# A change to a kernel

A Trainium2 kernel in raw Bass. Each change is traced through the code before it is run; then its result is given, and at the end why.

## The inputs

From the reference program:

~~~python
D_MODEL = 1024
BATCH = 1
SEQ = 256
DEPTH = 2
DEC_BATCH = 8
DEC_SEQ = 1
PAST_LEN = 1024
PAGE_SIZE = 128
N_A_LAYERS = DEPTH // 2
N_B_LAYERS = DEPTH - N_A_LAYERS
CHUNK = 128
GATE_WIDTH = 2 * D_MODEL
N_GATE_GROUPS = 8
GROUP_WIDTH = GATE_WIDTH // N_GATE_GROUPS
HEAD_DIM = 128
N_HEADS = D_MODEL // HEAD_DIM
ROT_DIM = HEAD_DIM // 4
ROPE_THETA = 500000.0
MOBA_BLOCK = 256
MOBA_TOPK = 3
Q_BLOCK = 64
N_EXPERT_GROUPS = 4
EXPERTS_PER_GROUP = 4
N_EXPERTS = N_EXPERT_GROUPS * EXPERTS_PER_GROUP
EXPERT_TOPK = 2
EXPERT_FF = D_MODEL // 2
EPS = 1e-6
kernel_name = 'hybrid_gmlp_moba_hmoe_step'
~~~

The reference program's inputs, by name, type and shape:

~~~text
x_prompt: float32 [1, 256, 1024]
x_sample: float32 [8, 1, 1024]
cache_k: float32 [80, 128, 8, 128]
cache_v: float32 [80, 128, 8, 128]
page_table: int32 [8, 8]
a_norm_g: float32 [1, 1024]
a_w_in: float32 [1, 1024, 4096]
a_ln_g: float32 [1, 2048]
a_ln_b: float32 [1, 2048]
a_w_s: float32 [1, 8, 128, 128]
a_b_s: float32 [1, 8, 128]
a_w_out: float32 [1, 2048, 1024]
kv_norm_g: float32 [1024]
w_kv: float32 [1024, 2048]
k_norm_g: float32 [128]
b_norm_g: float32 [1, 1024]
b_w_q: float32 [1, 1024, 1024]
q_norm_g: float32 [1, 128]
b_w_o: float32 [1, 1024, 1024]
moe_norm_g: float32 [2, 1024]
moe_w_rg: float32 [2, 1024, 4]
moe_b_rg: float32 [2, 4]
moe_w_re: float32 [2, 1024, 16]
moe_b_re: float32 [2, 16]
moe_w_gate: float32 [2, 16, 1024, 512]
moe_w_up: float32 [2, 16, 1024, 512]
moe_w_down: float32 [2, 16, 512, 1024]
~~~

## The kernel

This version passes the check below. Parts that the changes do not touch are left out, as marked.

~~~python
from contextlib import ExitStack
import concourse.bass as bass
from concourse import mybir
F32, I32 = mybir.dt.float32, mybir.dt.int32
ACT, ALU, AX = mybir.ActivationFunctionType, mybir.AluOpType, mybir.AxisListType
P = 128
D = 1024
KT = D // P
NP_TOK, NS = 256, 8
T = NP_TOK + NS
TILES = [(0, P), (P, P), (2 * P, NS)]
GW = 2 * D
# ... lines 13 to 20 left out
NE, NPAIR, EF = 16, 8, 512
FT = EF // P
NGRP, EPG = 4, 4
NPAGE, PAGE, NBLK = 8, 128, 4
CAP = 64
# ... lines 26 to 55 left out
    half = ROT // 2
# ... lines 57 to 96 left out
def program(nc, a, o):
    ctx = ExitStack()
    with ctx:
# ... lines 100 to 110 left out
        ident, ones, earlier = const("ident"), const("ones"), const("earlier")
# ... lines 112 to 157 left out
        hot = region(14700, 2, 3, 2 * CAP)
# ... lines 159 to 165 left out
        hg = region(12600, 2, KT, P)
        sg = region(9352, EF)
        he = region(9864, EF)
        heT = region(10376, FT, P)
# ... lines 170 to 187 left out
        heD = region(2376, FT, T)
# ... lines 189 to 218 left out
        PB = [ctx.enter_context(nc.psum_tensor(f"bank{i}", [P, 512], F32)) for i in range(8)]
# ... lines 220 to 229 left out
        def v_bank(j):
            return PB[V_BANKS[j]] if j < V_FIRST else PB[j % 2]
        def u_bank(j):
            return PB[j % 4]
        def y_bank(i, j):
            last_pair = isinstance(i, int) and i == NPAIR - 1
# ... lines 236 to 247 stand in the diff
            for s in range(first, first + slots):
                filled[s] += each * times
        def expert_stages(l):
            for name, first in (("gate", GATE0), ("up", UP0), ("down", DOWN0)):
                stage(f"{name}0_{l}", first[l])
            stage(f"gate_odd{l}", GATE_ODD[l], times=NPAIR // 2)
            stage(f"gate_even{l}", GATE_EVEN[l], times=NPAIR // 2 - 1)
# ... lines 255 to 261 stand in the diff
        expert_stages(0)
        def stage_at(name, slots, each=16):
            before[name] = list(filled)
            for s in slots:
                filled[s] += each
        for name in ("w_0", "w_1", "K0", "K1", "V0", "K2", "V1", "K3", "w_2", "V2", "K4", "V3", "K5", "V4", "K6", "V5",
                     "K7", "V6", "V7"):
            n = int(name[1:].replace("_", ""))
            if name[0] == "w":
                stage_at(name, W_QKV[n])
            else:
                stage_at(name, (K_SLOT if name[0] == "K" else V_SLOT)[n], each=64)
        stage_at("w_o", W_O)
        expert_stages(1)
        full = [sem(f"full{s}") for s in range(8)]
        def arrived(eng, name, slot, nth=1, each=16):
            eng.wait_ge(full[slot], before[name][slot] + each * nth)
# ... lines 279 to 281 left out
        xn_made, xn_turned, v_first = sem("xn_made"), sem("xn_turned"), sem("v_first")
# ... lines 283 to 299 left out
        lgT_made, lg_out, hr_out, hr_kept = (sem(n) for n in ["lgT_made", "lg_out", "hr_out", "hr_kept"])
        h_stored = sem("h_stored")
        half_read, HALVES_FROM = v_turned, CT // 4
        cleared = ws_masked
        soft_in, soft_out, chose_made, rank_out, many_set, moe_done = (sem(n) for n in [
            "soft_in", "soft_out", "chose_made", "rank_out", "many_set", "moe_done"])
        hx_made, HX = x_kept, KT
        first_out, FIRST_OUT = xn_made, 3
        first_lo, first_hi, FIRST_HG = ss0_made, rms0_made, 2
        rows_lo, rows_hi, first_turned = eps_set, wr_made, ws_turned
        gate_out, up_out, down_out = (pair_of(n) for n in ["gate_out", "up_out", "down_out"])
        hot_made, owner_out, owner_made, turned, hg_lo, hg_hi = (pair_of(n) for n in [
            "hot_made", "owner_out", "owner_made", "turned", "hg_lo", "hg_hi"])
        gr_load = [[sem(f"gr_load{l}{b}") for b in range(2)] for l in L2]
        silu_made, he_made, heT_out, heT_made = (pair_of(n) for n in ["silu_made", "he_made", "heT_out", "heT_made"])
        dr_lo, dr_hi, sT_made, y_out, y_added = (pair_of(n) for n in [
            "dr_lo", "dr_hi", "sT_made", "y_out", "y_added"])
        sD_made, hD_made, yD_out, yD_added = silu_made, he_made, y_out, y_added
        gcol_out, gcol_made, gD_out, gb_made = dr_lo, sT_made, heT_out, heT_made
        vecD = dr_hi
# ... lines 320 to 336 left out
        def slot(s, k):
            return W[:, s, :].rearrange("p (k n) -> p k n", k=k)
        @block.sync
        def _(sp):
            for t in range(2):
                sp.dma_start(xr[:, t, :], a["x_prompt"][0, t * P:(t + 1) * P, :]).then_inc(x_load[t], 16)
            sp.dma_start(xr[0:NS, 2, :], a["x_sample"].rearrange("b s d -> (b s) d")).then_inc(x_load[2], 16)
            w_in = w_rows(a["a_w_in"][0], KT)
            sp.dma_start(slot(0, 2)[:, 0, :], w_in[:, 0, GW:2 * GW]).then_inc(v_first, 16)
            sp.dma_start(slot(0, 2)[:, 1, :], w_in[:, 1, GW:2 * GW]).then_inc(full[0], 16)
            for q in range(1, 4):
                sp.dma_start(slot(q, 2), w_in[:, 2 * q:2 * q + 2, GW:2 * GW]).then_inc(full[q], 16)
            for q in range(4):
                sp.dma_start(slot(4 + q, 2), w_in[:, 2 * q:2 * q + 2, 0:GW]).then_inc(full[4 + q], 16)
            w_out = a["a_w_out"][0].rearrange("(c p) n -> p c n", p=P)
            sp.wait_ge(v_out, CT)
            for q in range(4):
                sp.wait_ge(ln_load, 32 * (q + 1))
                sp.dma_start(slot(q, 4), w_out[:, 4 * q:4 * q + 4, :]).then_inc(full[q], 16)
            def experts(layer):
                gate = a["moe_w_gate"][layer].rearrange("e (p k) n -> e p k n", k=KT)
                up = a["moe_w_up"][layer].rearrange("e (p k) n -> e p k n", k=KT)
                down = a["moe_w_down"][layer].rearrange("e (f p) n -> e p f n", p=P)
                def load(i, first, weights, k):
                    for e in range(2):
                        sp.dma_start(slot(first + e, k), weights[bass.ds(2 * i + e, 1)].rearrange("e p k n -> (e p) k n"))\
                            .then_inc(full[first + e], 16)
                load(0, GATE0[layer], gate, KT)
                if layer == 1:
                    sp.wait_ge(s_made, 4 * NS)
                load(0, UP0[layer], up, KT)
                if layer == 0:
                    sp.wait_ge(a_out, KT)
                else:
                    sp.wait_ge(pv_out, NS)
                load(0, DOWN0[layer], down, FT)
                if layer == 1:
                    sp.wait_ge(wo_out, KT)
                load(1, GATE_ODD[layer], gate, KT)
                def load_part(i, first, weights, k, part):
                    for e in range(2):
                        src = weights[2 * i + e:2 * i + e + 1].rearrange("e p k n -> (e p) k n")
                        sp.dma_start(slot(first + e, k)[:, part * k // 2:(part + 1) * k // 2, :],
                                     src[:, part * k // 2:(part + 1) * k // 2, :]).then_inc(full[first + e], 16)
                sp.wait_ge(half_read, HALVES_FROM + 2 * layer + 1)
                load_part(1, UP[layer], up, KT, 0)
                sp.wait_ge(gate_out[layer], 1)
                load_part(1, UP[layer], up, KT, 1)
                sp.wait_ge(half_read, HALVES_FROM + 2 * layer + 2)
                load_part(1, DOWN[layer], down, FT, 0)
                sp.wait_ge(up_out[layer], 1)
                load_part(1, DOWN[layer], down, FT, 1)
                sp.wait_ge(down_out[layer], 1)
                def load_pair(i, gate_slot):
                    sp.wait_ge(gate_out[layer], i - 1)
                    load(i, gate_slot, gate, KT)
                    sp.wait_ge(up_out[layer], i)
# ... lines 394 to 402 stand in the diff
                return ap.rearrange("(k p) n -> p k n", k=KT)
            w_kv = w_blocks(a["w_kv"])
            w_of = [w_blocks(a["b_w_q"][0]), w_kv[:, :, 0:D], w_kv[:, :, D:2 * D]]
            def load_half(m, half):
                s = W_QKV[m][half]
                sp.dma_start(slot(s, KT), w_of[m][:, :, 512 * half:512 * (half + 1)]).then_inc(full[s], 16)
            def load_pages(pool, slots, s, part):
                for g in range(4 * part, 4 * part + 4):
                    page = sp.value_load(pages[0:1, s * NPAGE + g:s * NPAGE + g + 1],
                                         min_val=0, max_val=pool.shape[0] - 1)
                    sp.dma_start(W[:, slots[s][part], (g % 4) * D:(g % 4 + 1) * D],
                                 pool[bass.ds(page, 1)].rearrange("a p h d -> (a p) (h d)"))\
                        .then_inc(full[slots[s][part]], 16)
            def load_k(s, part):
                load_pages(a["cache_k"], K_SLOT, s, part)
            def load_v(s, part):
                load_pages(a["cache_v"], V_SLOT, s, part)
            def load_w_o(part):
# ... lines 421 to 430 stand in the diff
                    (s_made, 6, load_v, 1, 0), (pv_out, 1, load_v, 1, 1),
                    (pv_out, 1, load_k, 3, 0), (unit_out, 6, load_k, 3, 1),
                    (s_made, 8, load_half, 2, 0), (s_made, 10, load_half, 2, 1),
                    (pv_out, 2, load_v, 2, 0), (pv_out, 2, load_v, 2, 1),
                    (unit_out, 8, load_k, 4, 0), (s_made, 12, load_k, 4, 1),
                    (s_made, 14, load_v, 3, 0), (pv_out, 3, load_v, 3, 1),
                    (pv_out, 3, load_k, 5, 0), (s_made, 16, load_k, 5, 1),
                    (unit_out, 10, load_v, 4, 0), (s_made, 18, load_v, 4, 1),
                    (pv_out, 4, load_k, 6, 0), (pv_out, 4, load_k, 6, 1),
                    (unit_out, 12, load_v, 5, 0), (s_made, 20, load_v, 5, 1),
                    (s_made, 22, load_k, 7, 0), (pv_out, 5, load_k, 7, 1),
# ... lines 442 to 444 left out
                sp.wait_ge(ready, n)
                if load in (load_half, load_k, load_v):
                    load(which, part)
                elif load is load_w_o:
                    load(part)
            sp.wait_ge(pv_out, NS - 1)
            experts(1)
            for t, (t0, n) in enumerate(TILES):
                sp.wait_ge(yr_made, t + 1)
                sp.wait_ge(yr_late, t + 1)
                dst = o["y_prompt"][0, t0:t0 + n, :] if t < 2 else o["y_sample"].rearrange("b s d -> (b s) d")
                sp.dma_start(dst, yr[0:n, t, :]).then_inc(y_stored, 16)
            sp.wait_ge(y_stored, 16 * 3)
            sp.wait_ge(stored, 16 * 4)
            sp.wait_ge(k_stored, 16 * 5)
        @block.gpsimd
        def _(pool):
            arrived(pool, "v", 0)
# ... lines 463 to 499 left out
            def moe(l):
# ... lines 501 to 516 left out
                with pool.If(flag <= LIMIT):
                    for i in range(2, NPAIR):
# ... lines 519 to 540 left out
        def _(act):
# ... lines 542 to 592 left out
            def moe(l, then):
# ... lines 594 to 607 left out
                def copy_hg(i, b):
                    act.wait_ge(turned[l], 2 * i - 1)
                    nc.scalar.activation(hg[:, b, 0:KT // 2, :], PB[0][:, :].rearrange("p (k s) -> p k s", s=P),
                                         ACT.Copy).then_inc(hg_lo[l], 1)
                load_table(ACT.Silu)
                act.wait_ge(first_out, FIRST_OUT + 2 * l + 1)
                nc.scalar.activation(gr[:, 0, 0:512], PB[0][:, :], ACT.Copy).then_inc(rows_lo, 1)
                act.wait_ge(first_turned, FIRST_OUT + 2 * l + 1)
                nc.scalar.activation(hg[:, 0, 0:KT // 2, :], PB[0][:, :].rearrange("p (k s) -> p k s", s=P), ACT.Copy)\
                    .then_inc(first_lo, 1)
# ... lines 618 to 638 stand in the diff
                    def all_tokens(i):
                        for c in range(2 * FT):
                            act.wait_ge(gD_out[l], i * (2 * FT) + c + 1)
                            wait_for(act, hD_made[l], i * (2 * FT) + c)
                            nc.scalar.activation(sgD, PB[c % 2][:, 0:T], ACT.Silu).then_inc(sD_made[l], 1)
                    all_tokens(0)
                    with act.Fori(1, NPAIR) as i:
# ... lines 646 to 715 left out
            for s in range(1, NS + 1):
# ... lines 717 to 732 left out
                elif s == 3:
                    keep_values(8)
                elif s == 4:
# ... lines 736 to 771 left out
        def _(pe):
            mm, tr = nc.tensor.matmul, nc.tensor.transpose
# ... lines 774 to 814 left out
            def turn_mixing():
# ... lines 816 to 823 left out
                mm(PB[2][0:NS, 0:NG], ones[0:1, 0:NS], wsr[0:1, :, 0], start=True, stop=True).then_inc(ws_turned, 1)
            def turn_v(j):
# ... lines 826 to 833 left out
                for t, (t0, n) in enumerate(TILES):
                    last = tr(PB[4 + t][0:n, (j % 4) * P:(j % 4 + 1) * P], vT[:, j, t0:t0 + n], ident)
                if j % 4 == 3:
                    last.then_inc(v_turned, 1)
            def mix(g):
# ... lines 839 to 843 left out
                for i in range(2):
                    for t, (t0, n) in enumerate(TILES):
                        to = PB[4 + g % 2][:, (2 * i + t) * P:(2 * i + t + 1) * P] if t < 2 else \
                            PB[6 + g % 2][:, i * NS:(i + 1) * NS]
                        last = mm(to, vr[0:n, t, (2 * g + i) * P:(2 * g + i + 1) * P],
                                  wsT[:, g, :] if t < 2 else d8[0:NS, g, :], start=True, stop=True)
                last.then_inc(mix_out, 1)
            def w_in_product(base, j, k, bank):
                return mm(bank[:, 0:T], slot(base + k // 2, 2)[:, k % 2, j * P:(j + 1) * P], hT[:, k, :],
                          start=(k == 0), stop=(k == KT - 1))
            for k in range(KT):
                h_ready(k)
                if k == 0:
                    pe.wait_ge(v_first, 16)
                elif k == 1 or k % 2 == 0:
                    arrived(pe, "v", k // 2)
# ... lines 860 to 875 left out
            for j in range(CT):
                if j >= 4:
                    pe.wait_ge(u_gelu, j - 3)
                elif j >= 2:
# ... lines 880 to 882 left out
                for k in range(KT):
                    if j == 0 and k % 2 == 0:
                        arrived(pe, "u", 4 + k // 2)
# ... lines 886 to 892 left out
            for j in range(KT):
# ... lines 894 to 897 left out
                for c in range(CT):
                    if j == 0 and c % 2 == 0:
                        pe.wait_ge(um_made, c + 2)
                    if j == 0:
                        if c % 4 == 0:
                            arrived(pe, "wout", c // 4)
                    last = mm(PB[j % 2][:, 0:T], slot(c // 4, 4)[:, c % 4, j * P:(j + 1) * P], vT[:, c, :],
# ... lines 905 to 913 left out
            def keep_clock(n):
                for _ in range(n):
                    mm(PB[1][:, 0:P], ident, ident, start=True, stop=True)
            def turn_y(k):
                pe.wait_ge(moe_done, KT + k + 1)
                for t, (t0, n) in enumerate(TILES):
                    last = tr(PB[3 * (k // 4) + t][0:n, (k % 4) * P:(k % 4 + 1) * P], xT[:, k, t0:t0 + n], ident)
                if k % 4 == 3:
                    last.then_inc(y_turned, 1)
            def moe(l):
                def weights_of(i, odd, nth):
# ... lines 925 to 931 stand in the diff
                              ident[0:32 + NGRP + NE, 0:32 + NGRP + NE])
                last.then_inc(lg_out, 1)
                keep_clock(8)
                pe.wait_ge(chose_made, l + 1)
                ranks = PB[2][:, 256:256 + 3 * NE]
                mm(ranks, earlier, chose.rearrange("p t e -> p (t e)"), start=True, stop=False)
                mm(ranks[:, NE:3 * NE].rearrange("p (t e) -> p t e", t=2), ones,
                   bc(chose[:, 0:1, :], [P, 2, NE]), start=False, stop=False)
                mm(ranks[:, 2 * NE:3 * NE], ones, chose[:, 1, :], start=False, stop=True).then_inc(rank_out, 1)
                keep_clock(3)
                def first_rows():
                    pe.wait_ge(hr_kept, 6 * l + 6)
                    pe.wait_ge(hot_made[l], 1)
                    for half in range(2):
                        for t, (t0, n) in enumerate(TILES):
                            last = mm(PB[half][:, :], hot[0:n, 0, t, :], hr[0:n, t, 512 * half:512 * (half + 1)],
                                      start=(t == 0), stop=(t == 2))
                        last.then_inc(first_out, 1)
                    for half, kept in ((0, rows_lo), (1, rows_hi)):
                        pe.wait_ge(kept, FIRST_HG + l + 1)
                        for k in range(KT // 2):
                            last = tr(PB[half][:, k * P:(k + 1) * P], gr[:, 0, (4 * half + k) * P:(4 * half + k + 1) * P], ident)
                        last.then_inc(first_turned, 1)
                def owners(i, b):
                    pe.wait_ge(hot_made[l], max(i, 1) + 1 if isinstance(i, int) else i + 1)
                    if not (isinstance(i, int) and i == 1):
                        pe.wait_ge(owner_made[l], max(i, 1) if isinstance(i, int) else i)
                    for t in range(3):
                        last = mm(PB[7][:, 0:3], hot[:, b, t, :], marks[:, b, t, :], start=(t == 0), stop=(t == 2))
                    last.then_inc(owner_out[l], 1)
                def turn_rows(n, b):
                    pe.wait_ge(gr_load[l][b], 16 * (n + 1))
                    for half in range(2):
                        for k in range(KT // 2):
                            last = tr(PB[half][:, k * P:(k + 1) * P],
                                      gr[:, b, (4 * half + k) * P:(4 * half + k + 1) * P], ident)
                        last.then_inc(turned[l], 1)
# ... lines 969 to 972 left out
                with pe.If(flag <= LIMIT):
                    def scatter(i, blocks=range(KT)):
                        if blocks[0] == 0:
                            pe.wait_ge(dr_lo[l], i + 1)
                            pe.wait_ge(dr_hi[l], i + 1)
                            pe.wait_ge(sT_made[l], i + 1)
                        for j in blocks:
                            if isinstance(i, int) and i == NPAIR - 1:
                                if j >= 2:
                                    pe.wait_ge(moe_done, l * KT + j - 1)
                            elif j >= 4:
                                pe.wait_ge(y_added[l], i * KT + j - 3)
                            last = mm(y_bank(i, j)[:, 0:T], dr[:, j, :], sT, start=True, stop=True)
                            last.then_inc(y_out[l], 1)
                            if l == 0 and isinstance(i, int) and i == NPAIR - 1 and j >= 2:
                                sum_square(1, sqB, j - 2)
                            if l == 1 and isinstance(i, int) and i == NPAIR - 1 and j >= 2:
                                turn_y(j - 2)
                    def pair(i, odd, nth):
                        first, last_pair = (isinstance(i, int) and i == n for n in (0, NPAIR - 1))
                        if first:
                            pe.wait_ge(first_lo, FIRST_HG + l + 1)
                        else:
                            pe.wait_ge(hg_lo[l], i)
                            pe.wait_ge(hg_hi[l], i)
                        gate, up, down = weights_of(i, odd, nth)
                        for (base, name, fill), bank, out in ((gate, PB[2], gate_out), (up, PB[3], up_out)):
                            for e in range(2):
                                arrived(pe, name, base + e, fill)
                            if not first:
                                pe.wait_ge(he_made[l], i)
                            for k in range(KT):
                                if first and k == KT // 2:
                                    pe.wait_ge(first_hi, FIRST_HG + l + 1)
                                for e in range(2):
                                    last = mm(bank[64 * e:64 * e + 64, :], hg[:, int(odd), k, CAP * e:CAP * (e + 1)],
                                              slot(base + e, KT)[:, k, :], start=(k == 0), stop=(k == KT - 1))
# ... lines 1010 to 1012 left out
                            if not first:
                                scatter(i - 1, range(0, KT // 2) if out is gate_out else range(KT // 2, KT))
                        if first:
                            owners(0, 0)
                        pe.wait_ge(he_made[l], i + 1)
                        if not first:
                            pe.wait_ge(y_added[l], i * KT - 3)
                        for f in range(FT):
                            last = tr(PB[6][:, f * P:(f + 1) * P], he[:, f * P:(f + 1) * P], ident)
                        last.then_inc(heT_out[l], 1)
                        if not first:
                            pe.wait_ge(y_added[l], i * KT)
                        if first:
                            turn_rows(0, 1)
                        if not (isinstance(i, int) and i >= NPAIR - 2):
                            owners(i + 2, int(odd))
                        if not (first or last_pair):
                            turn_rows(nth - int(odd), 1 - int(odd))
                        for e in range(2):
                            arrived(pe, down[1], down[0] + e, down[2])
                        pe.wait_ge(heT_made[l], i + 1)
                        if not first:
                            pe.wait_ge(dr_lo[l], i)
                            pe.wait_ge(dr_hi[l], i)
                        for f in range(FT):
                            for half in range(2):
                                for e in range(2):
                                    last = mm(PB[4 + half][64 * e:64 * e + 64, :], heT[:, f, CAP * e:CAP * (e + 1)],
# ... lines 1041 to 1053 stand in the diff
                        sum_square(1, sqB, KT - 1)
                    else:
                        turn_y(KT - 2)
                        turn_y(KT - 1)
                with pe.Else():
                    pe.wait_ge(h_stored, 48 * (l + 1))
                    pe.wait_ge(gr_load[l][1], 16)
                    pe.wait_ge(first_lo, FIRST_HG + l + 1)
                    pe.wait_ge(first_hi, FIRST_HG + l + 1)
                    for k in range(KT):
                        if k >= 2:
                            pe.wait_ge(hg_hi[l], k - 1)
                        for t, (t0, n) in enumerate(TILES):
                            last = tr(PB[k % 2][:, t0:t0 + n], hr[0:n, t, k * P:(k + 1) * P], ident[0:n, 0:n])
                        last.then_inc(turned[l], 1)
                    pe.wait_ge(hg_hi[l], KT)
                    def all_tokens(i, odd, nth):
                        for e in range(2):
                            pe.wait_ge(gb_made[l], i * 2 + e + 1)
                            for t, (t0, n) in enumerate(TILES):
                                last = mm(PB[7][:, t0:t0 + n], gb[0:n, t, :], ident[0:n, 0:n], start=True, stop=True)
                            last.then_inc(gcol_out[l], 1)
                            gate, up, down = weights_of(i, odd, nth)
                            for first, name, fill in (gate, up, down):
                                arrived(pe, name, first + e, fill)
                            for f in range(FT):
                                c = e * FT + f
                                wait_for(pe, hD_made[l], i * (2 * FT) + (c - 1 if c >= 2 else 0))
                                for base, bank in ((gate[0], PB[f % 2]), (up[0], PB[2 + f % 2])):
                                    for k in range(KT):
                                        last = mm(bank[:, 0:T], slot(base + e, KT)[:, k, f * P:(f + 1) * P], hT[:, k, :],
                                                  start=(k == 0), stop=(k == KT - 1))
                                    if e == 1 and f == FT - 1 and base == gate[0]:
                                        last.then_inc(gate_out[l], 1)
                                last.then_inc(gD_out[l], 1)
                            pe.wait_ge(hD_made[l], i * (2 * FT) + (e + 1) * FT)
                            for j in range(KT):
                                c = e * KT + j
                                wait_for(pe, yD_added[l], i * (2 * KT) + (c - 1 if c >= 2 else 0))
                                for f in range(FT):
                                    last = mm(PB[4 + j % 2][:, 0:T], slot(down[0] + e, FT)[:, f, j * P:(j + 1) * P], heD[:, f, :],
                                              start=(f == 0), stop=(f == FT - 1))
                                last.then_inc(yD_out[l], 1)
                        pe.wait_ge(yD_out[l], i * (2 * KT) + 2 * KT)
                        if isinstance(i, int) and i == 0:
                            pe.sem_inc(half_read, 2)
                        pe.sem_inc(up_out[l], 1)
                        pe.sem_inc(down_out[l], 1)
                    all_tokens(0, False, None)
                    with pe.Fori(0, NPAIR // 2 - 1) as j:
                        all_tokens(2 * j + 1, True, j + 1)
                        all_tokens(2 * j + 2, False, j + 1)
                    all_tokens(NPAIR - 1, True, NPAIR // 2)
# ... lines 1107 to 1114 left out
            def sample_part(m, h, h_base, banks):
                for half in range(2):
                    arrived(pe, f"w_{m}", W_QKV[m][half])
                    for k in range(KT):
# ... lines 1119 to 1121 left out
                        last = mm(banks[half][32 * c:32 * c + 32, :], h[:, k, T - 32:T], slot(W_QKV[m][half], KT)[:, k, :],
                                  start=(k < 4), stop=(k >= 4), tile_position=(0, 32 * c))
                last.then_inc(part_out, 1)
            def sample_sum(m, banks):
                pe.wait_ge(part_kept, 2 * m + 2)
                for half in range(2):
                    last = mm(banks[half][0:NS, :], const("sum4"), parts[m][:, half, :], start=True, stop=True)
                last.then_inc(sum_out, 1)
            def project(u, ks):
                m, half, t = unit(u)
                if ks[0] == 0:
                    if 10 > u >= 2 and u != 9:
                        pe.wait_ge(unit_normed, u - 1)
                    elif u == 9:
                        pe.wait_ge(vs_kept, 2)
                    elif u >= 10:
                        pe.wait_ge(vr_kept, u - 9)
                    arrived(pe, f"w_{m}", W_QKV[m][half])
                h = hk if m else hq
                for k in ks:
                    last = mm(PB[u % 2][:, :], h[:, k, t * P:(t + 1) * P], slot(W_QKV[m][half], KT)[:, k, :],
# ... lines 1143 to 1146 left out
            def turn(u):
# ... lines 1148 to 1150 left out
                for h in range(4):
                    last = tr(PB[2][:, h * P:(h + 1) * P], rw[:, u % 2, h * HD:(h + 1) * HD], ident)
                last.then_inc(turn_out, 1)
            def queries(s, half):
                mm(PB[6 + half][:, :], bc(ident[0:NS, s:s + 1], [NS, P]), q_s[0:NS, 512 * half:512 * (half + 1)],
# ... lines 1156 to 1167 left out
            mm(PB[5][:, 0:H * NS], ones[0:NS, :], ownx[0:NS, :, :].rearrange("p h s -> p (h s)"), start=True, stop=True)\
# ... lines 1169 to 1175 left out
            def prompt_logits(h):
# ... lines 1177 to 1181 left out
                mm(PB[0][:, 0:P], kq[:, H + h, 0:P], kq[:, h, 0:P], start=True, stop=True)
                mm(PB[0][:, P:3 * P], kq[:, H + h, P:2 * P], kq[:, h, 0:2 * P], start=True, stop=True).then_inc(ps_out, 1)
# ... lines 1184 to 1204 left out
            for s in range(1, NS + 1):
# ... lines 1206 to 1213 left out
                tr(PB[5][0:H, 128:256], pmx, ident).then_inc(pm_turned, 1)
# ... lines 1215 to 1222 left out
                mm(PB[3][:, 256:264], ones[0:H, :], dg[0:H, :], start=True, stop=True).then_inc(mb_out, 1)
# ... lines 1224 to 1234 left out
                mm(PB[5][:, 264:272], ones, rsum, start=True, stop=True).then_inc(den_out, 1)
# ... lines 1236 to 1291 left out
        def _(dve):
# ... lines 1293 to 1353 left out
            def norm_v(b):
                dve.wait_ge(ln_load, 32 * (b + 1))
                for t, (_, n) in enumerate(TILES):
                    part = vr[0:n, t, 512 * b:512 * (b + 1)]
                    ran(v.tensor_scalar(part, part, mv[0:n, t, 0:1], vrstd[0:n, t:t + 1], ALU.subtract, ALU.mult))
                settle()
                for i, op in ((0, ALU.mult), (1, ALU.add)):
                    for t, (_, n) in enumerate(TILES):
                        part = vr[0:n, t, 512 * b:512 * (b + 1)]
# ... lines 1363 to 1387 left out
            def moe(l, then):
# ... lines 1389 to 1430 left out
                def slots_of(i, b):
                    v.tensor_tensor(hot[:, b, :, :].rearrange("p t (e s) -> p t e s", e=2),
                                    bc(const("iota").unsqueeze(1).unsqueeze(1), [P, 3, 2, CAP]),
                                    bc(rank[:, :, bass.ds(2 * i, 2)].unsqueeze(3), [P, 3, 2, CAP]), ALU.is_equal)\
# ... lines 1435 to 1446 left out
                def onehot(i, b):
                    dve.wait_ge(owner_out[l], max(i - 1, 2) if isinstance(i, int) else i - 1)
                    v.tensor_copy(marks[:, b, :, 0:2], gates[:, :, bass.ds(2 * i, 2)])
                    slots_of(i, b)
                def owner_rows(i, b, n):
                    dve.wait_ge(owner_out[l], i + 1 if not (isinstance(i, int) and i == 1) else 1)
                    if not (isinstance(i, int) and i <= 2):
# ... lines 1454 to 1456 left out
                def copy_hg(i, b):
                    dve.wait_ge(turned[l], 2 * i)
                    v.tensor_copy(hg[:, b, KT // 2:KT, :], PB[1][:, :].rearrange("p (k s) -> p k s", s=P))\
                        .then_inc(hg_hi[l], 1)
# ... lines 1461 to 1463 left out
                v.tensor_copy(hg[:, 0, KT // 2:KT, :], PB[1][:, :].rearrange("p (k s) -> p k s", s=P)).then_inc(first_hi, 1)
                owner_rows(1, 1, 0)
                dve.wait_ge(many_set, l + 1)
                flag = dve.value_load(many[P - 1:P, 0:1], min_val=0, max_val=T)
                with dve.If(flag <= LIMIT):
                    def add_y(i, blocks=range(KT)):
                        for j in blocks:
                            dve.wait_ge(y_out[l], i * KT + j + 1)
                            v.tensor_tensor(xT[:, j, :], xT[:, j, :], y_bank(i, j)[:, 0:T], ALU.add).then_inc(
# ... lines 1473 to 1485 stand in the diff
                            dve.wait_ge(g_load, 16 * (SMALL_LOADS + 5 + l))
                        dve.wait_ge(owner_made[l], max(i + 1, 2) if known else i + 1)
                        for e in range(2):
                            last = v.tensor_scalar(sT[64 * e:64 * e + 64, :], places[64 * e:64 * e + 64, :],
                                                   owner[64 * e:64 * e + 64, b, 2:3], owner[64 * e:64 * e + 64, b, e:e + 1],
                                                   ALU.is_equal, ALU.mult)
                        last.then_inc(sT_made[l], 1)
                        if known and i == 0:
                            onehot(2, 0)
                            copy_hg(1, 1)
                        if not (known and i >= NPAIR - 2):
                            dve.wait_ge(sT_made[l], i + 1)
                            owner_rows(i + 2, b, n + b)
                        if not (known and i in (0, NPAIR - 1)):
                            copy_hg(i + 1, 1 - b)
                        if not (known and i >= NPAIR - 3):
                            onehot(i + 3, 1 - b)
                        dve.wait_ge(down_out[l], i + 1)
                        v.tensor_copy(*rows_of(1)).then_inc(dr_hi[l], 1)
                    pair(0, 0, 0)
                    with dve.Fori(0, NPAIR // 2 - 2) as j:
                        pair(2 * j + 1, 1, j)
                        pair(2 * j + 2, 0, j + 1)
                    for i in range(NPAIR - 3, NPAIR):
                        pair(i, i % 2, i // 2)
                    add_y(NPAIR - 1)
                    then()
                with dve.Else():
                    for k in range(KT):
                        dve.wait_ge(turned[l], k + 1)
                        v.tensor_copy(hT[:, k, :], PB[k % 2][:, 0:T]).then_inc(hg_hi[l], 1)
                    dve.wait_ge(hg_hi[l], KT)
                    own_steps = Chain(dve, vecD[l])
                    def all_tokens(i):
                        own_steps.base, own_steps.n = i * (2 * FT), 0
                        for e in range(2):
# ... lines 1522 to 1524 left out
                            wait_for(dve, hD_made[l], i * (2 * FT) + e * FT)
# ... lines 1526 to 1528 left out
                            for f in range(FT):
                                dve.wait_ge(sD_made[l], i * (2 * FT) + e * FT + f + 1)
# ... lines 1531 to 1538 left out
                    with dve.Fori(1, NPAIR) as i:
# ... lines 1540 to 1548 left out
            def keys(s, n):
# ... lines 1550 to 1556 left out
                k_slot = K_SLOT[s][g // 4]
                if n in (0, 8):
                    arrived(dve, f"K{s}", k_slot, each=64)
# ... lines 1560 to 1605 left out
            v.tensor_tensor(ownx[0:NS], bc(own8[0:NS, :].unsqueeze(2), [NS, H, NS]),
                            bc(ident[0:NS, 0:NS].unsqueeze(1), [NS, H, NS]), ALU.mult).then_inc(own_in, 1)
# ... lines 1608 to 1614 left out
            for s in range(1, NS + 1):
# ... lines 1616 to 1641 left out
                def maxima():
                    dve.wait_ge(pm_turned, s)
                    link(v.tensor_reduce(hm[0:H, :], PB[5][0:H, 128:256], AX.X, ALU.max))
                    v.tensor_scalar(dg[0:H, :], ident[0:H, 0:H], hm[0:H, 0:1], None, ALU.mult).then_inc(dg_made, 1)
# ... lines 1646 to 1671 left out
                for n in range(2 * NPAGE):
# ... lines 1673 to 1681 left out
                    if n in prompt_after:
                        part, nth = prompt_after[n]
# ... lines 1684 to 1720 left out
~~~

## The check

Each version is built for the chip and then run in the instruction-level simulator with its race detector on. The run must end, and the outputs must be finite and agree with the reference within bounds. A version can fail by a data race, a semaphore race, a deadlock, NaN or inf, wrong values, a read of memory that it has not written, or a refusal by the build. The simulator fills memory that was never written with NaN and refuses most reads of bytes that still belong to an earlier tile. The race detector takes semaphore waits and drains, with what follows from them, as order. Queue order serves between TensorE's matmuls and transposes, except in the row-tile case below; on another engine it does not order a compute instruction's write after an earlier compute instruction's read, whatever the distance. It also counts as data races, when nothing orders them, two engines on one PSUM bank and 32-partition quadrant, reads included; two matmuls from different row tiles of one tiling mode into one bank and quadrant; and two Pool instructions in which different Q7 cores both read or both write the same 16 partitions, the cores being counted from each operand's start partition. A wait on an engine's compute instruction covers its earlier compute instructions. Most reads of SBUF or PSUM bytes last written under another tensor's name are refused, padding included.

## Change 1, to the kernel above

~~~diff
--- before.py
+++ after.py
@@ -236,12 +236,12 @@
             return PB[(6, 7)[j % 2] if last_pair else (6, 7, 0, 1)[j % 4]]
         def unit(u):
             return u // 4, u % 4 // 2, u % 2
-        GATE0, UP0, DOWN0 = (4, 2), (6, 6), (0, 4)
-        GATE_ODD, GATE_EVEN, UP, DOWN = (2, 0), (0, 4), (4, 2), (6, 6)
-        W_QKV = [(0, 1), (2, 3), (7, 1)]
-        W_O = (1, 0)
-        K_SLOT = [(4, 5), (6, 7), (1, 5), (4, 2), (3, 5), (6, 2), (4, 0), (6, 7)]
-        V_SLOT = [(0, 4), (6, 0), (6, 0), (4, 0), (7, 3), (1, 5), (3, 2), (4, 5)]
+        GATE0, UP0, DOWN0 = (4, 4), (6, 0), (0, 6)
+        GATE_ODD, GATE_EVEN, UP, DOWN = (2, 2), (0, 6), (4, 4), (6, 0)
+        W_QKV = [(2, 3), (4, 5), (1, 3)]
+        W_O = (3, 2)
+        K_SLOT = [(6, 7), (0, 1), (3, 7), (6, 4), (5, 7), (0, 4), (6, 2), (0, 1)]
+        V_SLOT = [(2, 6), (0, 2), (0, 2), (6, 2), (1, 5), (3, 7), (5, 4), (6, 7)]
         filled, before = [0] * 8, {}
         def stage(name, first, slots=2, each=16, times=1):
             before[name] = list(filled)
@@ -255,7 +255,8 @@
             stage(f"up_early{l}", UP[l])
             stage(f"up{l}", UP[l], times=NPAIR - 1)
             stage(f"down_early{l}", DOWN[l])
-            stage(f"down{l}", DOWN[l], times=NPAIR - 1)
+            stage(f"down{l}", DOWN[l], times=NPAIR - 2)
+            stage(f"down_last{l}", GATE_EVEN[l], each=32)
         stage("v", 0, 4)
         stage("u", 4, 4)
         stage("wout", 0, 4)
@@ -394,9 +395,22 @@
                     load(i, UP[layer], up, KT)
                     sp.wait_ge(down_out[layer], i)
                     load(i, DOWN[layer], down, FT)
-                with sp.Fori(1, NPAIR // 2) as j:
+                with sp.Fori(1, NPAIR // 2 - 1) as j:
                     load_pair(2 * j, GATE_EVEN[layer])
                     load_pair(2 * j + 1, GATE_ODD[layer])
+                sp.wait_ge(gate_out[layer], NPAIR - 3)
+                load(NPAIR - 2, GATE_EVEN[layer], gate, KT)
+                sp.wait_ge(up_out[layer], NPAIR - 2)
+                load(NPAIR - 2, UP[layer], up, KT)
+                sp.wait_ge(gate_out[layer], NPAIR - 2)
+                load(NPAIR - 1, GATE_ODD[layer], gate, KT)
+                sp.wait_ge(down_out[layer], NPAIR - 2)
+                load(NPAIR - 2, DOWN[layer], down, FT)
+                sp.wait_ge(up_out[layer], NPAIR - 1)
+                load(NPAIR - 1, UP[layer], up, KT)
+                sp.wait_ge(gate_out[layer], NPAIR - 1)
+                load_part(NPAIR - 1, GATE_EVEN[layer], down, FT, 0)
+                load_part(NPAIR - 1, GATE_EVEN[layer], down, FT, 1)
             sp.wait_ge(u_out, CT)
             experts(0)
             def w_blocks(ap):
@@ -421,10 +435,10 @@
                 sp.dma_start(slot(W_O[part], 4), a["b_w_o"][0].rearrange("(h p) n -> p h n", p=P)[:, 4 * part:4 * part + 4, :])\
                     .then_inc(full[W_O[part]], 16)
             for ready, n, load, which, part in (
-                    (gate_out[0], NPAIR - 1, load_half, 0, 0), (gate_out[0], NPAIR - 1, load_half, 0, 1),
-                    (gate_out[0], NPAIR, load_half, 1, 0), (gate_out[0], NPAIR, load_half, 1, 1),
+                    (gate_out[0], NPAIR, load_half, 0, 0), (gate_out[0], NPAIR, load_half, 0, 1),
+                    (up_out[0], NPAIR, load_half, 1, 0), (up_out[0], NPAIR, load_half, 1, 1),
                     (page_load, 16, None, 0, 0),
-                    (up_out[0], NPAIR, load_k, 0, 0), (up_out[0], NPAIR, load_k, 0, 1),
+                    (down_out[0], NPAIR - 1, load_k, 0, 0), (down_out[0], NPAIR - 1, load_k, 0, 1),
                     (down_out[0], NPAIR, load_k, 1, 0), (down_out[0], NPAIR, load_k, 1, 1),
                     (unit_out, 2, load_v, 0, 0), (s_made, 2, load_v, 0, 1),
                     (unit_out, 4, load_k, 2, 0), (s_made, 4, load_k, 2, 1),
@@ -618,21 +632,31 @@
                 act.wait_ge(many_set, l + 1)
                 flag = act.value_load(many[P - 1:P, 0:1], min_val=0, max_val=T)
                 with act.If(flag <= LIMIT):
-                    def pair(i, b, last=False):
+                    def gate(i):
                         act.wait_ge(gate_out[l], i + 1)
                         nc.scalar.activation(sg, PB[2][:, :], ACT.Silu).then_inc(silu_made[l], 1)
+                    def keep_heT(i):
                         act.wait_ge(heT_out[l], i + 1)
                         nc.scalar.activation(heT, PB[6][:, :].rearrange("p (f s) -> p f s", f=FT), ACT.Copy)\
                             .then_inc(heT_made[l], 1)
-                        if not last:
-                            copy_hg(i + 1, 1 - b)
+                    def keep_down(i):
                         act.wait_ge(down_out[l], i + 1)
                         nc.scalar.activation(*rows_of(0), ACT.Copy).then_inc(dr_lo[l], 1)
+                    def pair(i, b):
+                        gate(i)
+                        keep_heT(i)
+                        copy_hg(i + 1, 1 - b)
+                        keep_down(i)
                     with act.Fori(0, NPAIR // 2 - 1) as q:
                         pair(2 * q, 0)
                         pair(2 * q + 1, 1)
-                    pair(NPAIR - 2, 0)
-                    pair(NPAIR - 1, 1, last=True)
+                    gate(NPAIR - 2)
+                    keep_heT(NPAIR - 2)
+                    copy_hg(NPAIR - 1, 1)
+                    gate(NPAIR - 1)
+                    keep_down(NPAIR - 2)
+                    keep_heT(NPAIR - 1)
+                    keep_down(NPAIR - 1)
                     then()
                 with act.Else():
                     act.wait_ge(hg_hi[l], KT)
@@ -925,7 +949,8 @@
                     if isinstance(i, int) and i == 0:
                         return (GATE0[l], f"gate0_{l}", 1), (UP0[l], f"up0_{l}", 1), (DOWN0[l], f"down0_{l}", 1)
                     gate = (GATE_ODD[l], f"gate_odd{l}", nth) if odd else (GATE_EVEN[l], f"gate_even{l}", nth)
-                    return gate, (UP[l], f"up{l}", i), (DOWN[l], f"down{l}", i)
+                    down = (GATE_EVEN[l], f"down_last{l}", 2) if isinstance(i, int) and i == NPAIR - 1 else (DOWN[l], f"down{l}", i)
+                    return gate, (UP[l], f"up{l}", i), down
                 pe.wait_ge(lgT_made, l + 1)
                 for t, (t0, n) in enumerate(TILES):
                     last = tr(PB[2][0:n, t * by_token:t * by_token + 32 + NGRP + NE], lgT[0:32 + NGRP + NE, t0:t0 + n],
@@ -1041,13 +1066,61 @@
                                               slot(down[0] + e, FT)[:, f, 512 * half:512 * (half + 1)],
                                               start=(f == 0), stop=(f == FT - 1))
                         last.then_inc(down_out[l], 1)
+                    def last_pairs():
+                        i6, i7 = NPAIR - 2, NPAIR - 1
+                        (gate6, up6, down6), (gate7, up7, down7) = weights_of(i6, False, NPAIR // 2 - 1), weights_of(i7, True, NPAIR // 2)
+                        def hidden(w, bank, b, out):
+                            for e in range(2):
+                                arrived(pe, w[1], w[0] + e, w[2])
+                            for k in range(KT):
+                                for e in range(2):
+                                    last = mm(bank[64 * e:64 * e + 64, :], hg[:, b, k, CAP * e:CAP * (e + 1)],
+                                              slot(w[0] + e, KT)[:, k, :], start=(k == 0), stop=(k == KT - 1))
+                            last.then_inc(out, 1)
+                        def turn_hidden(i):
+                            pe.wait_ge(he_made[l], i + 1)
+                            pe.wait_ge(y_added[l], i * KT - 3)
+                            for f in range(FT):
+                                last = tr(PB[6][:, f * P:(f + 1) * P], he[:, f * P:(f + 1) * P], ident)
+                            last.then_inc(heT_out[l], 1)
+                            pe.wait_ge(y_added[l], i * KT)
+                        def project_down(i, w):
+                            pe.wait_ge(heT_made[l], i + 1)
+                            pe.wait_ge(dr_lo[l], i)
+                            pe.wait_ge(dr_hi[l], i)
+                            for f in range(FT):
+                                if i == i6 and f == 0 or i == i7 and f % 2 == 0:
+                                    for e in range(2):
+                                        arrived(pe, w[1], w[0] + e, f // 2 + 1 if i == i7 else w[2])
+                                for half in range(2):
+                                    for e in range(2):
+                                        last = mm(PB[4 + half][64 * e:64 * e + 64, :], heT[:, f, CAP * e:CAP * (e + 1)],
+                                                  slot(w[0] + e, FT)[:, f, 512 * half:512 * (half + 1)],
+                                                  start=(f == 0), stop=(f == FT - 1))
+                            last.then_inc(down_out[l], 1)
+                        pe.wait_ge(hg_lo[l], i6)
+                        pe.wait_ge(hg_hi[l], i6)
+                        pe.wait_ge(he_made[l], i6)
+                        hidden(gate6, PB[2], 0, gate_out[l])
+                        scatter(NPAIR - 3, range(0, KT // 2))
+                        hidden(up6, PB[3], 0, up_out[l])
+                        scatter(NPAIR - 3, range(KT // 2, KT))
+                        turn_hidden(i6)
+                        turn_rows(NPAIR // 2 - 1, 1)
+                        pe.wait_ge(hg_lo[l], i7)
+                        pe.wait_ge(hg_hi[l], i7)
+                        hidden(gate7, PB[2], 1, gate_out[l])
+                        project_down(i6, down6)
+                        scatter(i6)
+                        hidden(up7, PB[3], 1, up_out[l])
+                        turn_hidden(i7)
+                        project_down(i7, down7)
                     pair(0, False, None)
                     with pe.Fori(0, NPAIR // 2 - 2) as j:
                         pair(2 * j + 1, True, j + 1)
                         pair(2 * j + 2, False, j + 1)
                     pair(NPAIR - 3, True, NPAIR // 2 - 1)
-                    pair(NPAIR - 2, False, NPAIR // 2 - 1)
-                    pair(NPAIR - 1, True, NPAIR // 2)
+                    last_pairs()
                     scatter(NPAIR - 1)
                     if l == 0:
                         sum_square(1, sqB, KT - 2)
@@ -1473,13 +1546,16 @@
                                 moe_done if isinstance(i, int) and i == NPAIR - 1 else y_added[l], 1)
                     def pair(i, b, n):
                         known = isinstance(i, int)
-                        if not (known and i == 0):
+                        if known and i == NPAIR - 1:
+                            add_y(i - 1)
+                        elif not (known and i == 0):
                             add_y(i - 1, range(0, KT // 2))
                         dve.wait_ge(silu_made[l], i + 1)
                         dve.wait_ge(up_out[l], i + 1)
                         v.tensor_tensor(he, sg, PB[3][:, :], ALU.mult).then_inc(he_made[l], 1)
                         if not (known and i == 0):
-                            add_y(i - 1, range(KT // 2, KT))
+                            if not (known and i == NPAIR - 1):
+                                add_y(i - 1, range(KT // 2, KT))
                         else:
                             dve.wait_ge(owner_out[l], 2)
                             v.tensor_copy(owner[:, 0, :], PB[7][:, 0:3]).then_inc(owner_made[l], 1)
~~~

### Trace

1. Hunks in order.
- Slot tables: every layer-1 expert slot, `W_QKV`, `W_O`, `K_SLOT` and `V_SLOT` change; layer-0 entries stay 4/6/0/2/0/4/6.
- `expert_stages`: `down{l}` counts NPAIR-2 fills, and a new `down_last{l}` sits on `GATE_EVEN` with `each=32`.
- SP `experts`: the loop is cut to j=1..2, then pairs 6 and 7 are loaded explicitly. Pair 7's down goes into `GATE_EVEN` as two `load_part` calls.
- SP table: new ready counts for `load_half` 0, `load_half` 1 and `load_k` 0.
- ACT: `pair` is split, and Silu of pair 7 moves before `keep_down(6)`.
- PE `weights_of`: pair 7's down is `(GATE_EVEN[l], "down_last", 2)`.
- PE `last_pairs`: pairs 6 and 7 interleave over PB2, PB3, PB4/5, PB6 and the y banks.
- DVE `pair`: at i=7 all of `add_y(6)` comes before `he`.

2. Slot tables. Is the renaming consistent? Layer 1 goes GATE0 2→4, UP0 6→0, DOWN0 4→6, ODD 0→2, EVEN 4→6, UP 2→4, DOWN 6→0. `W_QKV` (0,1)→(2,3), (7,1)→(1,3); `V_SLOT` (7,3)→(1,5). Each entry is the old one plus 2 mod 8, so reuse inside attention and layer 1 keeps its old waits. At the entry of layer 1, `load(0, GATE0)` fills 4,5, last used by V6 = (5,4), after `pv_out` 7. UP0 fills 0,1 (K7) after `s_made` 32. DOWN0 fills 6,7 (V7) after `pv_out` 8, and ODD fills 2,3 (`W_O`) after `wo_out`. These close. Omitted lines that might name slots directly cannot be judged.

3. Junction after layer 0. Pair 7 has gate in 2,3, up in 4,5, down in 0,1; down6 is in 6,7.
- `load_half` 0 into 2,3 waits `gate_out` 8: gate7 read.
- `load_half` 1 into 4,5 waits `up_out` 8: up7 read.
- `load_k` 0 into 6,7 waits `down_out` 7: down6 read.
- `load_k` 1 into 0,1 waits `down_out` 8: down7 read.
All four close. In the Else branch `gate_out` rises on the last gate matmul, and `up_out`, `down_out` rise after `yD_out`, so the same waits hold.

4. SP loads against their readers.
- gate6 into EVEN after `gate_out` 5 (pair 4 read it).
- up6 after `up_out` 6; gate7 into ODD after `gate_out` 6 (pair 5 read it).
- down6 after `down_out` 6; up7 after `up_out` 7.
- down7 into EVEN after `gate_out` 7, when gate6 has been read.
No write lands on weights still in use.

5. Fill counts. down: one early 16, then 6×16 for pairs 1..6; `arrived(..., i)` at i=6 asks before+96, which matches. EVEN: three gate fills (2, 4, 6), then 32 from the two parts. In the Else branch fill 2 asks before+32, the full sum, so both parts have landed. Totals agree.

6. PE `last_pairs`, possible deadlock.
- gate6 waits `hg_lo`, `hg_hi`, `he_made` ≥ 6; scatter(5) is split around up6 as before.
- `turn_hidden(6)` waits `he_made` 7, `y_added` 45 and 48; DVE pair 6 supplies them.
- `turn_rows(3, 1)` gives `turned` 13, 14; ACT `copy_hg(7,1)` and DVE `copy_hg(7,1)` answer with `hg_lo` 7 and `hg_hi` 7.
- gate7 gives `gate_out` 8, so ACT's early `gate(7)` proceeds before down6.
- `project_down(6)` gives `down_out` 7; ACT gives `dr_lo` 7 and DVE `dr_hi` 7.
- scatter(6) at j=4..7 needs `y_added` 49..52; DVE pair 7 opens with all of `add_y(6)`, so these arrive.
- up7, `he_made` 8, `y_added` 53 and 56, `heT_made` 8, then down7.
The chain ends with no cycle.

7. Reuse of buffers there.
- PB2 for gate7: Silu of pair 6 is behind `he_made` 7.
- sg overwritten by Silu 7: `gate_out` 8 follows PE's wait on `he_made` 7, so DVE has read sg.
- PB3 for up7: the same `he_made` 7.
- he at pair 7: DVE waits `up_out` 8, which is issued after the transposes of he6, and matmuls complete in order.
- heT: `heT_out` 8 follows down6's reads.
- dr: `down_out` 8 follows scatter(6).
- sT for pair 7: DVE has waited `y_out` 56.
- PB4/5 at down7: `dr_lo` 7 and `dr_hi` 7.
- PB6 at `turn_hidden(7)`: `y_added` 53 covers j=4, the last y use of bank 6; `heT_made` 7 was waited earlier. PB0/1 at scatter(6): `hg_lo` and `hg_hi` 7.
Every pair has an ordering wait.

8. The split down7. SP issues, with nothing between:
`load_part(NPAIR - 1, GATE_EVEN[layer], down, FT, 0)`
`load_part(NPAIR - 1, GATE_EVEN[layer], down, FT, 1)`
For layer 0, slot 0, both end in `.then_inc(full[first + e], 16)`, that is `full[0]`. With B the value before `down_last0`, the two DMAs take it to B+32. PE reads at f=0 after `arrived(pe, w[1], w[0] + e, f // 2 + 1 ...)`, i.e. `wait_ge(full[0], B + 16)`, and at f=2 after B+32.
Does B+16 mean part 0 has landed? Both DMAs are in flight. The Trainium skill's page on DMA bandwidth and descriptors states that two DMAs in flight sharing one semaphore can let a wait for the first 16 pass early, because the later DMA's engine completions fill the count. It also says completion on a queue is not FIFO. A mixture of both parts' increments can meet the wait while part 0's rows f=0,1 are still being written.

9. Is there some other order behind part 0? PE's other waits in `project_down(7)` are `heT_made`, `dr_lo` and `dr_hi`, none following this DMA. SP has no wait on `full` between the parts. The older split for pair 1 reads only after both fills: `up_early` plus `up` nth=1 gives 32, so no intermediate value was used. The page loads wait for 64 after four DMAs, and the opening weights use a separate `v_first` for the first half of slot 0. The new B+16 wait is of another kind, and nothing closes it.

10. Weighing. Slots, counts, the new interleave and the Else branch hold. The fault is in the `flag <= LIMIT` branch of both layers: the wait at B+16 on `full[GATE_EVEN + e]` can be met by either part's increments. It is an ambiguous semaphore wait first, with the unordered read of W as its consequence, so a semaphore race ranks above a data race. The forecast is a failure reported on that wait; the remaining doubt is whether the detector takes the two same-queue increments as ordered.

Verdict before the run: it fails with a semaphore race (chance of passing: 20 in 100).

### Result

The version failed with a semaphore race.

~~~text
SemaphoreRace: PE (I-4436) waits for semaphore $100 full0 >= 112, which can be met by SP (I-167) (incremented it to 112) and also by SP (I-169) (incremented it to 128): on hardware the wait may pass after either.
~~~

## Trying a fix

Step 8 of the trace found this: B is 96 on `full0`. I-167 is part 0's DMA (112), I-169 part 1's (128), and the PE's wait for 112 accepts either. An SP wait for part 0 before part 1 supplies the missing order and keeps both halves.

~~~diff
--- before.py
+++ after.py
@@ -411,4 +411,6 @@
                 sp.wait_ge(gate_out[layer], NPAIR - 1)
                 load_part(NPAIR - 1, GATE_EVEN[layer], down, FT, 0)
+                for e in range(2):
+                    arrived(sp, f"down_last{layer}", GATE_EVEN[layer] + e)
                 load_part(NPAIR - 1, GATE_EVEN[layer], down, FT, 1)
             sp.wait_ge(u_out, CT)
~~~

Part 1's increments now follow SP's waits for B+16 on both slots, so only part 0 can meet the PE's first wait, in both layers. Final counts stay B+32, which the Else branch needs. The new waits depend only on DMAs already issued, so they add no cycle. The remaining risk is a later fault, in layer 1 or attention, that the stopped run never reached. Chance of passing: 84 in 100.

The patched version passed the check.

The run confirms the cure within the simulator; the patched version was not run on a chip. Both halves and PE's separate waits stay, and the passed run also covers the rest of the change on the branches that it took. Given up is the overlap of part 0's and part 1's DMAs, and SP's later loads queue behind the new waits. Another place is PE's `arrived` in `project_down`: asking for both fills at f=0 would serve, at the price of the early start.

## Why change 1 failed

The rule is in the Trainium skill's DMA page: with two DMAs in flight on one semaphore, the later one's increments can fill the earlier one's count. An increment that a wait did not count is safe when it is ordered after the increments counted, as SP's waits now make it. Before the change pair 7's down came as one DMA per slot, waited for whole. On a chip the f=0 and f=1 matmuls could read rows that had not landed, so the harm is real (not run).

The trace in hindsight. Steps 8 and 9 decided it: step 8 found the intermediate wait that either part can meet, and step 9 rightly separated it from the pair 1 split, which reads only after both fills, and from the page loads, which wait for 64. The result settles step 10's doubt: the detector does not order two same-queue DMA increments. The patched version's pass supports the slot rotation and interleave closed in steps 2 to 7, for the simulated run only. It also bears on step 2's open point about direct slot names in omitted lines, since those lines ran in it.

To carry over. When several DMAs raise one semaphore, as the parts of a split slot load do, check for each wait that every increment it does not count is ordered after the wait or after the increments it does count; otherwise wait for the full total or use a semaphore for each part. With both parts in flight and nothing ordering them, a wait for the first 16 of 32 identifies neither part.
